# A change to a kernel

A Trainium2 kernel in raw Bass. Each change is traced through the code before it is run; then its result is given, and at the end why.

## The inputs

From the reference program:

~~~python
D_MODEL = 2048
BATCH = 1
SEQ = 256
DEPTH = 1
EPS = 1e-6
HALF_STEP = 0.5
MIX_WIDTH = D_MODEL
A_WIDTH = MIX_WIDTH // 2
A_HEAD_DIM = 128
A_HEADS = A_WIDTH // A_HEAD_DIM
A_CHUNK = 128
B_WIDTH = MIX_WIDTH - A_WIDTH
B_HEAD_DIM = 64
B_HEADS = B_WIDTH // B_HEAD_DIM
B_GROUPS = 2
B_STATE = 128
B_CONV = 4
B_CHUNK = 256
B_CONV_DIM = B_WIDTH + 2 * B_GROUPS * B_STATE
DT_MIN = 0.001
DT_MAX = 0.1
IN_PROJ_DIM = 2 * A_WIDTH + B_WIDTH + B_CONV_DIM + B_HEADS
D_FF = 5504
kernel_name = 'hybrid_gmlp_ssd_macaron_block'
~~~

The reference program's inputs, by name, type and shape:

~~~text
x: float32 [1, 256, 2048]
ffn1_norm_pre: float32 [1, 2048]
ffn1_norm_post: float32 [1, 2048]
ffn1_w_gate: float32 [1, 2048, 5504]
ffn1_w_up: float32 [1, 2048, 5504]
ffn1_w_down: float32 [1, 5504, 2048]
mix_norm_pre: float32 [1, 2048]
mix_norm_post: float32 [1, 2048]
w_in: float32 [1, 2048, 4624]
sgu_norm: float32 [1, 1024]
w_spatial: float32 [1, 8, 128, 128]
b_spatial: float32 [1, 8, 128]
conv_w: float32 [1, 4, 1536]
conv_b: float32 [1, 1536]
dt_bias: float32 [1, 16]
a_log: float32 [1, 16]
d_skip: float32 [1, 16]
ssm_norm: float32 [1, 1024]
w_out: float32 [1, 2048, 2048]
ffn2_norm_pre: float32 [1, 2048]
ffn2_norm_post: float32 [1, 2048]
ffn2_w_gate: float32 [1, 2048, 5504]
ffn2_w_up: float32 [1, 2048, 5504]
ffn2_w_down: float32 [1, 5504, 2048]
~~~

## The kernel

This version passes the check below. Parts that the changes do not touch are left out, as marked.

~~~python
import concourse.bass as bass
from concourse import mybir
from contextlib import ExitStack
F32 = mybir.dt.float32
F32R = mybir.dt.float32r
ACT = mybir.ActivationFunctionType
ALU = mybir.AluOpType
P = 128
EPS = 1e-6
RAW_SLOTS = 4
CHUNK = 16
def hybrid_block(nc, x_in, f1_pre, f1_post, f1_gate, f1_up, f1_down, mix_pre, mix_post, w_in,
                 sgu_norm, w_spatial, b_spatial, conv_w, conv_b, dt_bias, a_log, d_skip, ssm_norm,
                 w_out, f2_pre, f2_post, f2_gate, f2_up, f2_down, out):
    T, D = x_in.shape[1], x_in.shape[2]
    TT = T // P
    KD = D // P
    KF = f1_gate.shape[2] // P
    A_HEADS = w_spatial.shape[1]
    A_WIDTH = A_HEADS * P
    SSM_HEADS = dt_bias.shape[1]
    PAIRS = SSM_HEADS // 2
    B_WIDTH = PAIRS * P
    CONV_TILES = conv_b.shape[1] // P
    TAPS = conv_w.shape[1]
    PAD = TAPS - 1
    GROUPS = (CONV_TILES - PAIRS) // 2
    GROUP_PAIRS = PAIRS // GROUPS
    COL_U, COL_V, COL_Z = 0, A_WIDTH, 2 * A_WIDTH
    COL_CONV = COL_Z + B_WIDTH
    DT_ROW = P - SSM_HEADS
    COL_DT_WINDOW = w_in.shape[2] - P
# ... lines 33 to 35 left out
    W_TILES = 1 + CONV_TILES + A_HEADS + PAIRS + A_HEADS
# ... lines 37 to 47 left out
    PROJ = [("dt", 0, COL_DT_WINDOW)]
    PROJ += [("conv", c, COL_CONV + c * P) for c in range(CONV_TILES)]
    PROJ += [("v", h, COL_V + h * P) for h in range(A_HEADS)]
    PROJ += [("z", q, COL_Z + q * P) for q in range(PAIRS)]
    PROJ += [("u", h, COL_U + h * P) for h in range(A_HEADS)]
# ... lines 53 to 80 stand in the diff
    PARAM_ROWS = [("f1_pre", f1_pre), ("f1_post", f1_post), ("mix_pre", mix_pre), ("mix_post", mix_post),
                  ("f2_pre", f2_pre), ("f2_post", f2_post), ("sgu", sgu_norm), ("ssm", ssm_norm),
# ... lines 83 to 87 left out
    FIRST_ROWS = col
    column["conv_w"] = col
    PARAMS = col + TAPS * CONV_TILES
    assert FIRST_ROWS <= P and TAPS * CONV_TILES <= P
    ctx = ExitStack()
    with ctx:
        at = [(nc.sbuf_base + 31) // 32 * 32]
        def place(name, shape, dtype=F32, offset=None):
            size = 4
            for s in shape[1:]:
                size *= s
            if offset is None:
                offset = at[0]
                at[0] += (size + 31) // 32 * 32
            return nc.alloc_sbuf_tensor_at(name, shape, dtype, offset=offset)
# ... lines 103 to 106 left out
        xg = place("xg", [P, KD, 2 * T], F32R)
# ... lines 108 to 113 left out
        ident = place("ident", [P, P])
        root_table_scratch = place("root_table_scratch", [P, 1])
        ones = place("ones", [P, P])
# ... lines 117 to 131 left out
        x_squares = place("x_squares", [P, KD, T])
        w_rows = place("w_rows", [P, A_HEADS, P])
        assert at[0] <= mixed_end
        decay_group = [place("decay_group0", [P, GROUP_PAIRS, 2, T + P], offset=h_at + 8 * TILE),
                       place("decay_group1", [P, GROUP_PAIRS, 2, T + P], offset=h_at)]
        at[0] = mixed_end
        causal = place("causal", [P, P])
        x_rows = place("x_rows", [P, TT, B_WIDTH])
# ... lines 140 to 146 stand in the diff
        c_state = place("c_state", [P, GROUPS, T])
        proj = place("proj", [P, 2, T])
# ... lines 149 to 152 left out
        u_act = place("u_act", [P, 2, T])
        v_sum = place("v_sum", [P, T])
        y_square = place("y_square", [P, T])
# ... lines 156 to 161 stand in the diff
        a_rows = place("a_rows", [P, SSM_HEADS])
        skip = place("skip", [P, PAIRS])
        dt_raw, dt_abs, dt_exp, dt_one, dt_log, dt_den, dt_zero, dt, dt_a, decay_sum = (
            place(name, HT) for name in ("dt_raw", "dt_abs", "dt_exp", "dt_one", "dt_log", "dt_den",
                                         "dt_zero", "dt", "dt_a", "decay_sum"))
        v_var = place("v_var", [P, TT])
        v_scale = place("v_scale", [P, TT])
        assert at[0] <= h_end, (at[0], h_end)
        x_conv = place("x_conv", [P, PAIRS, T], offset=y_at)
        v_rows = place("v_rows", [P, TT, A_WIDTH], offset=y_at + 4 * PAIRS * T)
# ... lines 172 to 174 left out
        params_nat = place("params_nat", [P, 2, P])
# ... lines 176 to 178 left out
        acc = [psum("acc0", [P, 2, 512]), psum("acc1", [P, 2, 512])]
        bank_turn = psum("bank_turn", [P, 512])
        bank_decay = psum("bank_decay", [P, 512])
        bank_mix = psum("bank_mix", [P, 512])
        bank_sum = psum("bank_sum", [P, 512])
        bank_spread = bank_mix
        bank_gate = bank_decay
        end_banks = [bank_turn, bank_decay, bank_mix, bank_sum]
        def sem(name):
            return ctx.enter_context(nc.semaphore(name))
        raw_loaded = [sem(f"raw_loaded{s}") for s in range(RAW_SLOTS)]
        high_ready, low_ready, high_used, low_used = (
            sem(s) for s in ("high_ready", "low_ready", "high_used", "low_used"))
        low_half_ready, acc_read = sem("low_half_ready"), sem("acc_read")
        scaled_ready, silu_ready, product_ready, h_high_ready, h_ready = (
            sem(s) for s in ("scaled_ready", "silu_ready", "product_ready", "h_high_ready", "h_ready"))
        squares_ready, square_sum_ready = sem("squares_ready"), sem("square_sum_ready")
        row_sums, variance_ready, inverse_ready, root_ready, diag_made, scale_spread = (
            sem(s) for s in ("row_sums", "variance_ready", "inverse_ready", "root_ready", "diag_made",
                             "scale_spread"))
# ... lines 199 to 209 stand in the diff
            sem(s) for s in ("x_turned", "out_turned", "out_copied", "out_copied_act", "stored"))
        mixer_loaded, masks_ready, w_masked = sem("mixer_loaded"), sem("masks_ready"), sem("w_masked")
        proj_ready, conv_started, conv_step, conv_act_ready = (
            sem(s) for s in ("proj_ready", "conv_started", "conv_step", "conv_act_ready"))
        turned, turn_read = sem("turned"), sem("turn_read")
        summed, sum_read = sem("summed"), sem("sum_read")
        gate_summed, gate_read, last_u_ready = sem("gate_summed"), sem("gate_read"), sem("last_u_ready")
        dt_step_dve, dt_step_act, dt_ready, da_ready = (
            sem(s) for s in ("dt_step_dve", "dt_step_act", "dt_ready", "da_ready"))
        diag_ready, decay_spread, decay_clamped, decay_exp, decay_ready, x_dt_ready = (
            sem(s) for s in ("diag_ready", "decay_spread", "decay_clamped", "decay_exp", "decay_ready",
# ... lines 221 to 228 left out
        v_step, v_inverse, v_scale_ready, v_rows_ready = (
            sem(s) for s in ("v_step", "v_inverse", "v_scale_ready", "v_rows_ready"))
        u_ready, ya_step, ya_raw_ready, ya_high_ready, ya_ready = (
            sem(s) for s in ("u_ready", "ya_step", "ya_raw_ready", "ya_high_ready", "ya_ready"))
        block = ctx.enter_context(nc.Block())
        def at_least(eng, s, value):
            if not (isinstance(value, int) and value <= 0):
                eng.wait_ge(s, value)
        def f32(ap):
            return ap.bitcast(F32)
        def spread(ap, shape, *axes):
            for a in axes:
                ap = ap.unsqueeze(a)
            return ap.to_broadcast(shape)
# ... lines 243 to 248 stand in the diff
        def phase(name):
            n0, t0 = first[name]
            return n0, n0 % RAW_SLOTS, t0, t0 % 2
        PRE = {"gate1": 0, "proj": 1, "gate2": 2}
# ... lines 253 to 257 left out
        GROUP = 2
        X_GROUPS = KD // GROUP
        def x_tiles(g):
            return slice(GROUP * g, GROUP * (g + 1))
        @block.sync
        def _(sp):
# ... lines 264 to 267 left out
            def rows(w):
# ... lines 269 to 308 left out
        def _(act):
            def split_high(n, s, blocks):
                s %= RAW_SLOTS
                act.wait_ge(raw_loaded[s], n * 4 + (16 - 4 * s))
                at_least(act, high_used, n - 1)
                at_least(act, low_ready, n - 1)
                act.activation(high[:, s % 2, 0:blocks, :], raw[:, s, 0:blocks, :],
                               ACT.Copy).then_inc(high_ready, 1)
# ... lines 317 to 333 left out
            def result_tile(n_end, t, parity, d, r, gain, split, norm=None):
# ... lines 335 to 341 left out
                act.wait_ge(acc_read, t + 1)
# ... lines 343 to 346 left out
                act.activation(y[:, bass.ds(d, 1), :], total[:].unsqueeze(1), ACT.Copy,
                               scale=gain(d)).then_inc(y_ready, 1)
                if norm is not None and split is not None:
                    split_high(*split)
# ... lines 351 to 363 stand in the diff
                n0, s0, t0, p0 = phase(gate_phase)
                p = PRE[gate_phase]
# ... lines 366 to 375 left out
            def down(which, down_phase, post_name):
                n0, s0, t0, p0 = phase(down_phase)
# ... lines 378 to 389 left out
                with act.Fori(0, KD // 2 - 1) as i:
                    for u in range(2):
                        tile(i * 8 + (n0 + 4 * u), s0, i * 2 + (t0 + u), p0 + u, i * 2 + u,
                             i * 2 + (r0 + u), gain_at, DOWN[0:2])
                for d in (KD - 2, KD - 1):
# ... lines 395 to 410 stand in the diff
            act.dma_start(w_rows[:], w_spatial[0].rearrange("h t s -> t h s")).then_inc(mixer_loaded, 16)
            act.dma_start(b_rows[:].rearrange("p h t -> p (h t)"),
                          b_spatial.rearrange("l h t -> l (h t)").to_broadcast([P, A_HEADS * P])
# ... lines 414 to 420 left out
            def activate(i):
                kind, k, _ = PROJ[i]
# ... lines 423 to 447 left out
            def conv_silu(c):
                act.wait_ge(conv_step, PAD * (c + 1))
                to = (x_conv[:, c, :] if c < PAIRS else b_state[:, c - PAIRS, :]
                      if c < PAIRS + GROUPS else c_state[:, c - PAIRS - GROUPS, :])
                act.activation(to, conv[:], ACT.Silu).then_inc(conv_act_ready, 1)
            def mixer_job(kind, k):
                if kind == "dt_rows":
                    act.wait_ge(turn_read, TURNS.index((kind, k)) + 1)
                    act.activation(dt_abs[:], dt_raw[:], ACT.Abs).then_inc(dt_step_act, 1)
                    act.wait_ge(dt_step_act, 1)
# ... lines 458 to 484 stand in the diff
                                   x_conv[:, qs, :], ACT.Copy).then_inc(yb_high_ready, 1)
                elif kind == "gating":
                    act.wait_ge(ya_raw_ready, k + 1)
                    act.activation(mixed[:, k, 0:T], gated[:], ACT.Copy).then_inc(ya_high_ready, 1)
# ... lines 489 to 503 left out
            n0, s0, t0, p0 = phase("wout")
# ... lines 505 to 521 left out
        def _(dve):
            def split_low(n, s, blocks):
                s %= RAW_SLOTS
                dve.wait_ge(high_ready, n + 1)
                at_least(dve, low_used, n - 1)
                dve.tensor_tensor(low[:, s % 2, 0:blocks, :], raw[:, s, 0:blocks, :],
                                  f32(high[:, s % 2, 0:blocks, :]), ALU.subtract).then_inc(low_ready, 1)
# ... lines 529 to 553 left out
            def scale_diagonal(m):
# ... lines 555 to 560 left out
                for t in range(TT):
                    last = dve.tensor_scalar(scale_diag[:, t, :], ident[:], token_scale[:, t:t + 1], None,
# ... lines 563 to 568 left out
            def scale_y(b, g):
                ys = y[:, x_tiles(g), :]
                dve.tensor_tensor(ys, ys, spread(bank_spread[:, 0:T], [P, GROUP, T], 1),
                                  ALU.mult).then_inc(y_scaled, 1)
# ... lines 573 to 576 left out
            def x_low(p, g):
                for k in range(GROUP * g, GROUP * (g + 1)):
                    dve.wait_ge(xg_high_ready, KD * p + k + 1)
                    dve.scalar_tensor_tensor(xg[:, k, T:2 * T], x[:, k, :], param(GAIN[p], k),
                                             f32(xg[:, k, 0:T]), ALU.mult,
# ... lines 582 to 592 stand in the diff
                                      x_squares[:, 4 * c:4 * c + 4, :], ALU.add
                                      ).then_inc(x_square_sum_ready, 1)
# ... lines 595 to 606 left out
            def ffn(which, gate_phase, down_phase):
                n0, s0, t0, p0 = phase(gate_phase)
# ... lines 609 to 616 left out
                n0, s0, t0, p0 = phase(down_phase)
# ... lines 618 to 626 left out
                with dve.Fori(0, KD // 2 - 1) as i:
                    for u in range(2):
                        tile(i * 8 + (n0 + 4 * u), s0, i * 2 + (t0 + u), p0 + u, i * 2 + (r0 + u),
                             DOWN[0:2])
# ... lines 631 to 653 stand in the diff
            n0, s0, t0, p0 = phase("proj")
            def conv_taps(c):
# ... lines 656 to 666 left out
            def mixer_job(kind, k):
                if kind == "dt_rows":
                    dve.wait_ge(turned, TURNS.index((kind, k)) + 1)
# ... lines 670 to 678 stand in the diff
                    dt_chain(dve.tensor_scalar(dt_zero[:], dt_den[:], 0.0, None, ALU.is_equal))
                    dt_chain(dve.tensor_tensor(dt_den[:], dt_den[:], dt_zero[:], ALU.add))
                    dt_chain(dve.reciprocal(dt_den[:], dt_den[:]))
                elif kind == "dt":
# ... lines 683 to 685 left out
                    dt_chain(dve.tensor_tensor(dt_log[:], dt_log[:], dt_exp[:], ALU.mult))
                    dve.scalar_tensor_tensor(dt[:], dt_raw[:], 0.0, dt_log[:], ALU.max,
                                             ALU.add).then_inc(dt_ready, 1)
# ... lines 689 to 698 stand in the diff
                    dve.tensor_copy(decay_sum[:], sums).then_inc(sum_read, 1)
                elif kind == "scores":
                    dve.wait_ge(summed, SUMS.index((kind, k)) + 1)
                    dve.tensor_tensor(scores[:, k, 0:P], bank_sum[:, 0:P], causal[:], ALU.mult)
                    dve.tensor_copy(scores[:, k, P:T], bank_sum[:, P:T])
                    dve.tensor_tensor(scores[:, k, T:T + P], bank_sum[:, T:T + P], causal[:],
                                      ALU.mult).then_inc(sum_read, 1)
                elif kind == "decay":
                    dve.wait_ge(decay_spread, k + 1)
                    decay = decay_group[k // GROUP_PAIRS][:, k % GROUP_PAIRS]
                    for e in range(2):
                        for t, to, source in ((0, slice(0, T), slice(e * T, (e + 1) * T)),
                                              (1, slice(T, T + P), slice(e * T + P, (e + 1) * T))):
                            last = dve.tensor_scalar(decay[:, e, to], bank_decay[:, source],
# ... lines 713 to 715 left out
                elif kind == "masked":
                    decay = decay_group[k // GROUP_PAIRS][:, k % GROUP_PAIRS]
                    dve.wait_ge(decay_exp, k // 2 + 1)
                    dve.tensor_tensor(decay, decay,
                                      spread(scores[:, k // GROUP_PAIRS, :], [P, 2, T + P], 1),
                                      ALU.mult).then_inc(decay_ready, 1)
                elif kind == "mix":
                    dve.wait_ge(ssm_out, k + 1)
                    dve.scalar_tensor_tensor(x_conv[:, k, :], x_conv[:, k, :], skip[:, k:k + 1],
                                             bank_mix[:, 0:T], ALU.mult, ALU.add).then_inc(ssm_read, 1)
                elif kind == "v_norm":
                    dve.wait_ge(summed, SUMS.index((kind, k)) + 1)
                    dve.tensor_scalar(v_var[:], bank_sum[:, 0:TT], 1.0 / A_WIDTH, EPS, ALU.mult,
# ... lines 729 to 734 stand in the diff
                                          ALU.mult).then_inc(v_rows_ready, 1)
                elif kind == "group_norm":
                    dve.wait_ge(summed, SUMS.index((kind, k)) + 1)
                    dve.tensor_scalar(group_var[:], bank_sum[:, 0:T], 1.0 / (GROUP_PAIRS * P), EPS,
# ... lines 739 to 762 stand in the diff
                                      ALU.subtract).then_inc(ya_ready, 1)
            for i, (kind, k, _) in enumerate(PROJ):
# ... lines 765 to 769 left out
                dve.tensor_tensor(gate_up[:, i % 2, :], acc[accumulator][:, bank, 0:T], low_half[:, 0, :],
                                  ALU.add).then_inc(acc_read, 1)
# ... lines 772 to 786 left out
            n0, s0, t0, p0 = phase("wout")
# ... lines 788 to 800 left out
            for g in range(4):
                dve.wait_ge(out_turned, 2 * g + 1)
                dve.tensor_copy(out_nat[:, 0, g * 512:(g + 1) * 512],
# ... lines 804 to 810 stand in the diff
            pool.affine_select(out=ident[:], in_=ident[:], pattern=[[-1, P]], compare_op=ALU.not_equal,
                               fill=1.0, base=0, channel_multiplier=1).then_inc(consts_ready, 1)
# ... lines 813 to 819 left out
            def add_residual(b):
                for g in range(X_GROUPS):
# ... lines 822 to 833 stand in the diff
            n0, s0, t0, p0 = phase("proj")
            pool.wait_ge(row_sums, 3)
# ... lines 836 to 860 left out
            def square_v(k):
                pool.wait_ge(v_act_ready, k + 1)
                pool.tensor_tensor(v_square[:], v_act[:, k % 2, :], v_act[:, k % 2, :],
                                   ALU.mult).then_inc(v_square_ready, 1)
                pool.wait_ge(v_square_ready, k + 1)
                if k == 0:
                    pool.tensor_copy(v_sum[:], v_square[:]).then_inc(v_sum_ready, 1)
                else:
# ... lines 869 to 877 stand in the diff
                    to = conv_in[:, k % 2, PAD:PAD + T]
                else:
                    if i >= 2 and PROJ[i - 2][0] in ACTIVATED:
                        pool.wait_ge(ACTIVATED[PROJ[i - 2][0]], PROJ[i - 2][1] + 1)
                    to = proj[:, i % 2, :]
                pool.tensor_tensor(to, gate_up[:, i % 2, :], pre_scale[:], ALU.mult).then_inc(proj_ready, 1)
                before, kb, _ = PROJ[i - 1]
# ... lines 885 to 887 left out
                    square_v(kb)
# ... lines 889 to 897 stand in the diff
                        for t in range(TT):
                            rows = x_rows[:, t, q * P:(q + 1) * P].rearrange("p (e d) -> p e d", e=2)
                            pool.tensor_tensor(rows, rows, spread(dt[:, 2 * q:2 * q + 2, t], [P, 2, 64], 2),
                                               ALU.mult).then_inc(x_dt_ready, 1)
# ... lines 902 to 907 left out
        def _(pe):
            def chunk(n, s, blocks, moving, k0, bank, start, stop, order=None, wait_for=None,
                      between=None):
                order = order or list(range(blocks))
                pe.wait_ge(high_ready, n + 1)
                for b in order:
                    if wait_for is not None:
                        wait_for(k0 + b)
                    last = pe.matmul(bank, high[:, s % 2, b, :], moving[:, k0 + b, :],
                                     start=start and b == order[0], stop=False)
                last.then_inc(high_used, 1)
                if between is not None:
                    between()
                pe.wait_ge(low_ready, n + 1)
                for b in order:
                    last = pe.matmul(bank[:, 0:T], low[:, s % 2, b, :], moving[:, k0 + b, 0:T],
                                     start=False, stop=stop and b == order[-1])
                last.then_inc(low_used, 1)
            def first_chunks(n, s, p, banks):
                pe.wait_ge(high_ready, n + 2)
                pe.wait_ge(low_ready, n + 2)
                for k in range(KD):
                    pe.wait_ge(xg_ready, KD * p + k + 1)
                    ends = k == KD - 1
                    for c in range(2):
                        last = pe.matmul(banks[c], high[:, (s + c) % 2, k, :], xg[:, k, :],
                                         start=(k == 0), stop=False)
                        if ends:
                            last.then_inc(high_used, 1)
                    for c in range(2):
                        last = pe.matmul(banks[c][:, 0:T], low[:, (s + c) % 2, k, :], xg[:, k, 0:T],
                                         start=False, stop=ends)
                        if ends:
                            last.then_inc(low_used, 1)
# ... lines 942 to 963 left out
            def hidden_tile(n, s, t, parity, norm=None):
# ... lines 965 to 970 left out
                chunk(n + 1, s + 1, KD, xg, 0, bank[:, 1, :], True, True)
            def ffn(which, gate_phase, down_phase):
# ... lines 973 to 979 stand in the diff
                    for u in (1, 2):
                        hidden_tile(i * 4 + (n0 + 2 * u), s0 + 2 * u, i * 2 + (t0 + u), p0 + u)
                for j in REST:
                    hidden_tile(n0 + 2 * j, s0 + 2 * j, t0 + j, p0 + j)
                n0, s0, t0, p0 = phase(down_phase)
# ... lines 985 to 990 left out
                with pe.Fori(0, KD // 2) as i:
                    for u in range(2):
                        tile(i * 8 + (n0 + 4 * u), i * 2 + (t0 + u), p0 + u)
                post_norm(2 * which)
            def transpose(to, source):
# ... lines 996 to 1010 stand in the diff
                                         x_nat[:, t, (GROUP * g + k) * P:(GROUP * g + k + 1) * P])
                last.then_inc(x_turned, 1)
# ... lines 1013 to 1019 stand in the diff
                    pe.wait_ge(variance_ready, 3)
                else:
                    pe.wait_ge(sum_read, n)
# ... lines 1023 to 1029 stand in the diff
                    elif kind == "x_rows":
                        pe.wait_ge(conv_act_ready, k + 1)
                        source = x_conv[:, k, :]
                    else:
# ... lines 1034 to 1046 stand in the diff
                    pe.wait_ge(da_ready, 1)
                    pe.wait_ge(masks_ready, 3)
# ... lines 1049 to 1053 left out
                elif kind == "scores":
                    sum_begins(job)
                    pe.wait_ge(conv_act_ready, CONV_TILES)
                    pe.matmul(bank_sum[:, 0:T], b_state[:, k, 0:P], c_state[:, k, :], start=True, stop=True)
                    pe.matmul(bank_sum[:, T:T + P], b_state[:, k, P:T], c_state[:, k, P:T], start=True,
                              stop=True).then_inc(summed, 1)
# ... lines 1060 to 1066 stand in the diff
                    pe.wait_ge(decay_ready, k + 1)
                    pe.wait_ge(x_dt_ready, TT * (k + 1))
                    at_least(pe, ssm_read, k)
                    for e in range(2):
                        rows, head = slice(64 * e, 64 * e + 64), slice(k * P + 64 * e, k * P + 64 * e + 64)
                        pe.matmul(bank_mix[rows, 0:T], x_rows[:, 0, head], decay[:, e, 0:T], start=True,
                                  stop=False)
                        last = pe.matmul(bank_mix[rows, P:T], x_rows[:, 1, head], decay[:, e, T:T + P],
                                         start=False, stop=True)
                    last.then_inc(ssm_out, 1)
                elif kind == "v_norm":
                    sum_begins(job)
                    pe.wait_ge(v_sum_ready, A_HEADS)
                    for t in range(TT):
                        last = pe.matmul(bank_sum[:, t:t + 1], v_sum[:, t * P:(t + 1) * P], ones[:, 0:1],
                                         start=True, stop=True)
                    last.then_inc(summed, 1)
                elif kind == "group_norm":
                    sum_begins(job)
# ... lines 1086 to 1092 stand in the diff
                    else:
                        pe.wait_ge(gate_read, k)
                    for c in range(TT):
                        last = pe.matmul(bank_gate[:, c * P:(c + 1) * P], v_rows[:, c, k * P:(k + 1) * P],
                                         w_cols[:, k, :], start=True, stop=True)
                    last.then_inc(gate_summed, 1)
            n0, s0, t0, p0 = phase("proj")
            pe.wait_ge(acc_read, t0)
            def bank_of(i):
                accumulator, bank = proj_acc(i)
                return acc[accumulator][:, bank, :]
            first_chunks(n0, s0, 1, [bank_of(0), bank_of(1)])
            for i in range(W_TILES):
                if i > 1:
                    pe.wait_ge(acc_read, t0 + i - 3)
                    chunk(n0 + i, s0 + i, KD, xg, 0, bank_of(i), True, True,
                          between=(lambda: pre_sums(1)) if i == 2 else None)
                    if i == 2:
                        spread_scale(2)
                for job in JOBS[i]:
                    mixer_job(*job)
            n0, s0, t0, p0 = phase("wout")
            order = list(range(A_HEADS, KD)) + list(range(A_HEADS))
            def mixed_ready(k):
                if k == order[0]:
                    pe.wait_ge(yb_ready, GROUPS)
                if k == 0:
                    pe.wait_ge(ya_ready, A_HEADS - 1)
                if k == A_HEADS - 1:
                    pe.wait_ge(ya_ready, A_HEADS)
            with pe.Fori(0, KD // 4) as i:
                for u in range(4):
                    at_least(pe, acc_read, i * 4 + (t0 + u - 1))
                    chunk(i * 4 + (n0 + u), s0 + u, KD, mixed, 0, acc[(p0 + u) % 2][:, 0, :], True, True,
                          order=order, wait_for=mixed_ready)
# ... lines 1128 to 1134 stand in the diff
                        pe.wait_ge(y_scaled, 3 * X_GROUPS)
                    if n == 3:
# ... lines 1137 to 1139 left out
                    for k in range(4):
                        last = transpose(end_banks[n % 4][:, k * P:(k + 1) * P],
                                         x[:, 4 * g + k, t * P:(t + 1) * P])
                    last.then_inc(out_turned, 1)
# ... lines 1144 to 1147 left out
def kernel(**inputs):
# ... lines 1149 to 1157 left out
    shape = inputs["x"].shape
# ... lines 1159 to 1162 left out
~~~

## The check

Each version is built for the chip and then run in the instruction-level simulator with its race detector on. The run must end, and the outputs must be finite and agree with the reference within bounds. A version can fail by a data race, a semaphore race, a deadlock, NaN or inf, wrong values, a read of memory that it has not written, or a refusal by the build. The simulator fills memory that was never written with NaN and refuses most reads of bytes that still belong to an earlier tile.

## Change 1, to the kernel above

~~~diff
--- before.py
+++ after.py
@@ -53,28 +53,35 @@
     AT = {(kind, index): i for i, (kind, index, _) in enumerate(PROJ)}
     JOBS = {i: [] for i in range(W_TILES)}
     JOBS[3] += [("dt_rows", 0)]
-    JOBS[4] += [("spatial_w", 0), ("dt_log", 0)]
-    JOBS[5] += [("spatial_w", 1)]
+    JOBS[4] += [("dt_plus_one", 0)]
+    JOBS[5] += [("dt_log", 0)]
     JOBS[6] += [("dt", 0)]
-    JOBS[7] += [("decay_sum", 0)]
+    JOBS[8] += [("decay_sum", 0)]
     for c in range(PAIRS):
         JOBS[AT["conv", c] + 5] += [("x_rows", c)]
+    V_NORM_AT = AT["v", A_HEADS - 1] + 2
     for h in range(A_HEADS):
         JOBS[AT["v", h] + 1] += [("v_rows", h)]
-        JOBS[AT["u", h]] += [("gating", h)]
+        JOBS[AT["u", h]] += [("gate_sum", h)]
+        JOBS[min(AT["u", h] + 1, W_TILES - 1)] += [("gating", h)]
+        if h % 2 == 1:
+            JOBS[V_NORM_AT + h // 2] += [("spatial_w", h // 2)]
+    for step in range(3):
+        JOBS[V_NORM_AT + step] += [(("v_norm", "v_root", "v_scale")[step], 0)]
     SCORES_AT = AT["conv", CONV_TILES - 1] + 2
     for g in range(GROUPS):
         JOBS[SCORES_AT + g] += [("scores", g)]
-        JOBS[AT["z", (g + 1) * GROUP_PAIRS - 1] + 2] += [("group_norm", g)]
-    JOBS[AT["v", A_HEADS - 1] + 2] += [("v_norm", 0)]
+        for step in range(3):
+            JOBS[AT["z", (g + 1) * GROUP_PAIRS - 1] + 2 + step] += [
+                (("group_norm", "group_root", "group_low")[step], g)]
     for q in range(PAIRS):
-        diag_at = 7 + 3 * (q // 2) + q % 2
+        diag_at = 8 + 3 * (q // 2) + q % 2
         JOBS[diag_at] += [("diag", q)]
-        JOBS[diag_at + 1] += [("decay", q)]
+        JOBS[diag_at + 2] += [("decay", q)]
         if q % 2 == 1:
-            JOBS[diag_at + 2] += [("decay_exp", q // 2)]
-        JOBS[SCORES_AT + 1 + q] += [("masked", q)]
-        JOBS[SCORES_AT + 2 + q] += [("mix", q)]
+            JOBS[diag_at + 3] += [("decay_exp", q // 2)]
+        JOBS[SCORES_AT + 2 + q] += [("masked", q)]
+        JOBS[SCORES_AT + 4 + q] += [("mix", q)]
     JOB_ORDER = [job for i in range(W_TILES) for job in JOBS[i]]
     TURNS = [j for j in JOB_ORDER if j[0] in ("dt_rows", "spatial_w", "x_rows", "v_rows")]
     SUMS = [j for j in JOB_ORDER if j[0] in ("decay_sum", "scores", "v_norm", "group_norm")]
@@ -140,7 +147,7 @@
         w_cols = place("w_cols", [P, A_HEADS, P])
         b_rows = place("b_rows", [P, A_HEADS, P])
         scores = place("scores", [P, GROUPS, T + P])
-        diag = place("diag", [P, 2, TT, P])
+        diag = place("diag", [P, 2, 2, TT, P])
         conv_in = place("conv_in", [P, 2, T + 8])
         conv = place("conv", [P, T])
         b_state = place("b_state", [P, GROUPS, T])
@@ -156,6 +163,7 @@
         y_sum = place("y_sum", [P, GROUPS, T])
         group_var = place("group_var", [P, T])
         group_scale = place("group_scale", [P, T])
+        gate = place("gate", [P, 2, T])
         gated = place("gated", [P, T])
         HT = [P, SSM_HEADS, TT]
         dt_bias_rows = place("dt_bias_rows", [P, SSM_HEADS])
@@ -199,11 +207,12 @@
         pre_scale_ready = sem("pre_scale_ready")
         y_ready, y_scaled, x_ready = sem("y_ready"), sem("y_scaled"), sem("x_ready")
         xg_high_ready, xg_ready = sem("xg_high_ready"), sem("xg_ready")
-        x_squares_ready, last_squares_ready, x_square_sum_ready = (
-            sem(s) for s in ("x_squares_ready", "last_squares_ready", "x_square_sum_ready"))
+        x_squares_ready, pool_squares_ready, x_square_sum_ready = (
+            sem(s) for s in ("x_squares_ready", "pool_squares_ready", "x_square_sum_ready"))
+        x_copied_dve, x_copied_act = sem("x_copied_dve"), sem("x_copied_act")
         x_loaded = [sem(f"x_loaded{q}") for q in range(4)]
-        consts_ready, params_cleared, params_loaded, params_turned, params_ready = (
-            sem(s) for s in ("consts_ready", "params_cleared", "params_loaded",
+        consts_ready, params_loaded, params_turned, params_ready = (
+            sem(s) for s in ("consts_ready", "params_loaded",
                              "params_turned", "params_ready"))
         root_table = sem("root_table")
         x_turned, out_turned, out_copied, out_copied_act, stored = (
@@ -243,6 +252,9 @@
         def proj_acc(i):
             last = W_TILES - 1
             return (phase("proj")[3] + last + last // 2 - i // 2) % 2, i % 2
+        def turn_half(job):
+            half = TURNS.index(job) % 2
+            return bank_turn[:, half * 2 * P:(half + 1) * 2 * P]
         def param(name, index):
             c = column[name] + index
             return params[:, c:c + 1]
@@ -351,13 +363,29 @@
             def root(m, scale):
                 act.wait_ge(inverse_ready, m + 1)
                 act.activation(token_scale[:], token_inverse[:], ACT.Sqrt, scale=scale).then_inc(root_ready, 1)
+            def copy_input(g):
+                if g == 0:
+                    act.wait_ge(params_ready, 1)
+                if g % 2 == 1:
+                    act.wait_ge(x_turned, g + 1)
+                    act.activation(x[:, x_tiles(g), :],
+                                   end_banks[g % 4][:].rearrange("p (k t) -> p k t", k=GROUP),
+                                   ACT.Copy).then_inc(x_copied_act, 1)
+                    act.wait_ge(x_copied_act, g // 2 + 1)
+                else:
+                    act.wait_ge(x_copied_dve, g // 2 + 1)
             def pre_norm(p):
                 for g in range(X_GROUPS):
-                    act.wait_ge(x_ready, X_GROUPS * p + g + 1)
+                    if p == 0:
+                        copy_input(g)
+                    else:
+                        act.wait_ge(x_ready, X_GROUPS * (p - 1) + g + 1)
                     for k in range(GROUP * g, GROUP * (g + 1)):
                         act.activation(xg[:, k, 0:T], x[:, k, :], ACT.Copy,
                                        scale=param(GAIN[p], k)).then_inc(xg_high_ready, 1)
-                    if 0 < g:
+                    if p == 0 and g >= X_GROUPS - 2:
+                        split_high(g - (X_GROUPS - 2), g - (X_GROUPS - 2), CHUNK)
+                    if p > 0 and g > 0:
                         act.activation(x_squares[:, x_tiles(g - 1), :], x[:, x_tiles(g - 1), :],
                                        ACT.Square).then_inc(x_squares_ready, 1)
             def ffn(which, gate_phase, down_phase, post_name):
@@ -395,16 +423,12 @@
                     after = DOWN[0:2] if d < KD - 1 else None if which == 1 else [CHUNK, CHUNK]
                     tile(n0 + 4 * d, s0, t0 + d, p0 + d, d, r0 + d, gain_at, after,
                          (b, POST[b][2]) if d == KD - 1 else None)
-            act.wait_ge(params_cleared, 1)
             for name, vector in PARAM_ROWS:
                 c, rows = column[name], vector.shape[1] // P
                 act.dma_start(params_nat[c:c + rows, 0, :],
                               vector[0].rearrange("(j p) -> j p", p=P)).then_inc(params_loaded, 16)
             act.dma_start(params_nat[0:TAPS * CONV_TILES, 1, :],
                           conv_w[0].rearrange("k (j p) -> (k j) p", p=P)).then_inc(params_loaded, 16)
-            split_high(0, 0, CHUNK)
-            split_high(1, 1, CHUNK)
-            act.wait_ge(params_ready, 1)
             ffn(0, "gate1", "down1", "f1_post")
             pre_norm(1)
             n0, s0, t0, p0 = phase("proj")
@@ -458,27 +482,28 @@
                     act.activation(dt_exp[:], dt_abs[:], ACT.Exp, scale=-1.0).then_inc(dt_step_act, 1)
                     act.wait_ge(mixer_loaded, 6 * 16)
                     act.activation(a_rows[:], a_rows[:], ACT.Exp).then_inc(dt_step_act, 1)
-                elif kind == "dt":
+                elif kind == "dt_log":
                     act.wait_ge(dt_step_dve, 1)
                     act.activation(dt_log[:], dt_one[:], ACT.Ln).then_inc(dt_step_act, 1)
-                elif kind in ("x_rows", "v_rows"):
-                    n = TURNS.index((kind, k))
-                    act.wait_ge(turned, n + 1)
-                    to = x_rows if kind == "x_rows" else v_rows
-                    act.activation(to[:, :, k * P:(k + 1) * P],
-                                   bank_turn[:, 0:TT * P].rearrange("p (t d) -> p t d", t=TT),
+                elif kind in ("x_rows", "v_rows", "spatial_w"):
+                    act.wait_ge(turned, TURNS.index((kind, k)) + 1)
+                    to = (x_rows[:, :, k * P:(k + 1) * P] if kind == "x_rows" else
+                          v_rows[:, :, k * P:(k + 1) * P] if kind == "v_rows" else
+                          w_cols[:, 2 * k:2 * k + 2, :])
+                    act.activation(to, turn_half((kind, k)).rearrange("p (t d) -> p t d", t=2),
                                    ACT.Copy).then_inc(turn_read, 1)
                 elif kind == "decay_exp":
                     act.wait_ge(decay_clamped, 2 * k + 2)
                     pairs = decay_group[2 * k // GROUP_PAIRS]
                     q = 2 * k % GROUP_PAIRS
                     act.activation(pairs[:, q:q + 2], pairs[:, q:q + 2], ACT.Exp).then_inc(decay_exp, 1)
-                elif kind == "v_norm":
+                elif kind == "v_root":
                     act.wait_ge(v_inverse, 1)
                     act.activation(v_scale[:], v_var[:], ACT.Sqrt).then_inc(v_scale_ready, 1)
-                elif kind == "group_norm":
+                elif kind == "group_root":
                     act.wait_ge(group_inverse, k + 1)
                     act.activation(group_scale[:], group_var[:], ACT.Sqrt).then_inc(group_scale_ready, 1)
+                elif kind == "group_low":
                     act.wait_ge(yb_normed, GROUP_PAIRS * (k + 1))
                     qs = slice(k * GROUP_PAIRS, (k + 1) * GROUP_PAIRS)
                     act.activation(mixed[:, PAIRS + k * GROUP_PAIRS:PAIRS + (k + 1) * GROUP_PAIRS, 0:T],
@@ -582,11 +607,13 @@
                                              ALU.subtract).then_inc(xg_ready, 1)
             def add_squares(p):
                 for c in range(1, 4):
-                    if c < 3:
-                        dve.wait_ge(x_squares_ready, (X_GROUPS - 1) * p + 2 * c + 2)
+                    if p == 0:
+                        dve.wait_ge(pool_squares_ready, 2 * c + 2)
+                    elif c < 3:
+                        dve.wait_ge(x_squares_ready, (X_GROUPS - 1) * (p - 1) + 2 * c + 2)
                     else:
-                        dve.wait_ge(x_squares_ready, (X_GROUPS - 1) * (p + 1))
-                        dve.wait_ge(last_squares_ready, p + 1)
+                        dve.wait_ge(x_squares_ready, (X_GROUPS - 1) * p)
+                        dve.wait_ge(pool_squares_ready, X_GROUPS + p)
                     if c > 1:
                         dve.wait_ge(x_square_sum_ready, 3 * p + c - 1)
                     dve.tensor_tensor(x_squares[:, 0:4, :], x_squares[:, 0:4, :],
@@ -631,23 +658,21 @@
                 for d in (KD - 2, KD - 1):
                     after = DOWN[0:2] if d < KD - 1 else None if which == 1 else [CHUNK, CHUNK]
                     tile(n0 + 4 * d, s0, t0 + d, p0 + d, r0 + d, after, d == KD - 1)
-            split_low(0, 0, CHUNK)
-            split_low(1, 1, CHUNK)
             dve.wait_ge(params_turned, 1)
             dve.tensor_copy(params[:, 0:FIRST_ROWS], bank_sum[:, 0:FIRST_ROWS])
             dve.tensor_copy(params[:, FIRST_ROWS:PARAMS],
                             bank_sum[:, P:P + PARAMS - FIRST_ROWS]).then_inc(params_ready, 1)
+            dve.wait_ge(params_ready, 1)
             for g in range(X_GROUPS):
-                dve.wait_ge(x_turned, g + 1)
-                dve.tensor_copy(x[:, x_tiles(g), :],
-                                end_banks[g % 4][:].rearrange("p (k t) -> p k t", k=GROUP)
-                                ).then_inc(x_ready, 1)
-                if g == 0:
-                    dve.wait_ge(params_ready, 1)
-                dve.wait_ge(x_ready, g + 1)
-                if g > 0:
-                    x_low(0, g - 1)
-            x_low(0, X_GROUPS - 1)
+                if g % 2 == 0:
+                    dve.wait_ge(x_turned, g + 1)
+                    dve.tensor_copy(x[:, x_tiles(g), :],
+                                    end_banks[g % 4][:].rearrange("p (k t) -> p k t", k=GROUP)
+                                    ).then_inc(x_copied_dve, 1)
+                    dve.wait_ge(x_copied_dve, g // 2 + 1)
+                x_low(0, g)
+            split_low(0, 0, CHUNK)
+            split_low(1, 1, CHUNK)
             add_squares(0)
             ffn(0, "gate1", "down1")
             update(0)
@@ -670,9 +695,9 @@
                     dve.wait_ge(mixer_loaded, 6 * 16)
                     dve.tensor_tensor(
                         dt_raw[:],
-                        bank_turn[:, 0:TT * P].rearrange("p (t d) -> p d t", t=TT)[:, DT_ROW:P, :],
+                        turn_half((kind, k)).rearrange("p (t d) -> p d t", t=TT)[:, DT_ROW:P, :],
                         spread(dt_bias_rows[:], HT, 2), ALU.add).then_inc(turn_read, 1)
-                elif kind == "dt_log":
+                elif kind == "dt_plus_one":
                     dve.wait_ge(dt_step_act, 2)
                     dt_chain(dve.tensor_scalar(dt_one[:], dt_exp[:], 1.0, None, ALU.add))
                     dt_chain(dve.tensor_scalar(dt_den[:], dt_one[:], -1.0, None, ALU.add))
@@ -689,10 +714,6 @@
                     dve.wait_ge(dt_ready, 1)
                     dve.scalar_tensor_tensor(dt_a[:], dt[:], -1.0, spread(a_rows[:], HT, 2), ALU.mult,
                                              ALU.mult).then_inc(da_ready, 1)
-                elif kind == "spatial_w":
-                    dve.wait_ge(turned, TURNS.index((kind, k)) + 1)
-                    dve.tensor_copy(w_cols[:, 4 * k:4 * k + 4, :],
-                                    bank_turn[:].rearrange("p (h t) -> p h t", h=4)).then_inc(turn_read, 1)
                 elif kind == "decay_sum":
                     dve.wait_ge(summed, SUMS.index((kind, k)) + 1)
                     sums = bank_sum[:, 0:TT * SSM_HEADS].rearrange("p (t h) -> p h t", t=TT)
@@ -729,6 +750,7 @@
                                       ALU.add).then_inc(sum_read, 1)
                     dve.wait_ge(sum_read, SUMS.index((kind, k)) + 1)
                     dve.reciprocal(v_var[:], v_var[:]).then_inc(v_inverse, 1)
+                elif kind == "v_scale":
                     dve.wait_ge(v_scale_ready, 1)
                     for t in range(TT):
                         dve.tensor_scalar(v_rows[:, t, :], v_rows[:, t, :], v_scale[:, t:t + 1], None,
@@ -739,24 +761,28 @@
                                       ALU.mult, ALU.add).then_inc(sum_read, 1)
                     dve.wait_ge(sum_read, SUMS.index((kind, k)) + 1)
                     dve.reciprocal(group_var[:], group_var[:]).then_inc(group_inverse, 1)
+                elif kind == "group_root":
                     dve.wait_ge(group_scale_ready, k + 1)
                     for q in range(k * GROUP_PAIRS, (k + 1) * GROUP_PAIRS):
                         dve.scalar_tensor_tensor(x_conv[:, q, :], x_conv[:, q, :], param("ssm", q),
                                                  group_scale[:], ALU.mult, ALU.mult).then_inc(yb_normed, 1)
+                elif kind == "group_low":
                     dve.wait_ge(yb_high_ready, k + 1)
                     qs = slice(k * GROUP_PAIRS, (k + 1) * GROUP_PAIRS)
                     ks = slice(A_HEADS + k * GROUP_PAIRS, A_HEADS + (k + 1) * GROUP_PAIRS)
                     dve.tensor_tensor(mixed[:, ks, T:2 * T], x_conv[:, qs, :], f32(mixed[:, ks, 0:T]),
                                       ALU.subtract).then_inc(yb_ready, 1)
-                elif kind == "gating":
+                elif kind == "gate_sum":
                     dve.wait_ge(gate_summed, k + 1)
-                    at_least(dve, ya_ready, k)
-                    dve.tensor_tensor(gated[:].rearrange("p (c t) -> p c t", c=TT),
+                    at_least(dve, ya_raw_ready, k - 1)
+                    dve.tensor_tensor(gate[:, k % 2, :].rearrange("p (c t) -> p c t", c=TT),
                                       bank_gate[:, 0:T].rearrange("p (c t) -> p c t", c=TT),
                                       spread(b_rows[:, k, :], [P, TT, P], 1), ALU.add).then_inc(gate_read, 1)
+                elif kind == "gating":
                     dve.wait_ge(gate_read, k + 1)
                     dve.wait_ge(u_ready, k + 1)
-                    dve.tensor_tensor(gated[:], gated[:], u_act[:, k % 2, :],
+                    at_least(dve, ya_ready, k)
+                    dve.tensor_tensor(gated[:], gate[:, k % 2, :], u_act[:, k % 2, :],
                                       ALU.mult).then_inc(ya_raw_ready, 1)
                     dve.wait_ge(ya_high_ready, k + 1)
                     dve.tensor_tensor(mixed[:, k, T:2 * T], gated[:], f32(mixed[:, k, 0:T]),
@@ -804,7 +830,6 @@
                                 end_banks[(2 * g) % 4][:]).then_inc(out_copied, 1)
         @block.gpsimd
         def _(pool):
-            pool.memset(params_nat[:], 0.0).then_inc(params_cleared, 1)
             pool.memset(ones[:], 1.0).then_inc(consts_ready, 1)
             pool.memset(ident[:], 0.0).then_inc(consts_ready, 1)
             pool.wait_ge(consts_ready, 2)
@@ -822,12 +847,15 @@
                     pool.wait_ge(y_scaled, X_GROUPS * b + g + 1)
                     xs = x[:, x_tiles(g), :]
                     pool.tensor_tensor(xs, xs, y[:, x_tiles(g), :], ALU.add).then_inc(x_ready, 1)
+            def group_squares(g):
+                xs = x[:, x_tiles(g), :]
+                pool.tensor_tensor(x_squares[:, x_tiles(g), :], xs, xs, ALU.mult).then_inc(pool_squares_ready, 1)
             def last_squares(p):
-                pool.wait_ge(x_ready, X_GROUPS * (p + 1))
-                xs = x[:, x_tiles(X_GROUPS - 1), :]
-                pool.tensor_tensor(x_squares[:, x_tiles(X_GROUPS - 1), :], xs, xs,
-                                   ALU.mult).then_inc(last_squares_ready, 1)
-            last_squares(0)
+                pool.wait_ge(x_ready, X_GROUPS * p)
+                group_squares(X_GROUPS - 1)
+            for g in range(X_GROUPS):
+                pool.wait_ge((x_copied_dve, x_copied_act)[g % 2], g // 2 + 1)
+                group_squares(g)
             sum_squares(0)
             add_residual(0)
             last_squares(1)
@@ -869,9 +897,7 @@
                     pool.tensor_tensor(v_sum[:], v_sum[:], v_square[:], ALU.add).then_inc(v_sum_ready, 1)
                 pool.wait_ge(v_sum_ready, k + 1)
             ACTIVATED = {"v": v_act_ready, "z": z_ready, "u": u_ready}
-            for i, (kind, k, _) in enumerate(PROJ):
-                if i == W_TILES - 1:
-                    break
+            for i, (kind, k, _) in enumerate(PROJ[:-1]):
                 pool.wait_ge(acc_read, t0 + i + 1)
                 if kind == "conv":
                     at_least(pool, conv_step, PAD * (k - 1))
@@ -889,9 +915,9 @@
                 for job, q in JOBS[i]:
                     if job == "diag":
                         pool.wait_ge(sum_read, SUMS.index(("decay_sum", 0)) + 1)
-                        at_least(pool, decay_spread, q)
+                        at_least(pool, decay_spread, q - 1)
                         shape = [P, 2, TT, P]
-                        pool.tensor_tensor(diag[:], spread(ident[:], shape, 1, 1),
+                        pool.tensor_tensor(diag[:, q % 2], spread(ident[:], shape, 1, 1),
                                            spread(decay_sum[:, 2 * q:2 * q + 2, :], shape, 3),
                                            ALU.mult).then_inc(diag_ready, 1)
                         pool.wait_ge(turn_read, TURNS.index(("x_rows", q)) + 1)
@@ -973,7 +999,12 @@
                 n0, s0, t0, p0 = phase(gate_phase)
                 p = PRE[gate_phase]
                 at_least(pe, acc_read, t0 - 1)
-                first_chunks(n0, s0, p, [acc[p0][:, 0, :], acc[p0][:, 1, :]])
+                if p == 0:
+                    for c in range(2):
+                        chunk(n0 + c, s0 + c, KD, xg, 0, acc[p0][:, c, :], True, True,
+                              wait_for=lambda k: pe.wait_ge(xg_ready, k + 1))
+                else:
+                    first_chunks(n0, s0, p, [acc[p0][:, 0, :], acc[p0][:, 1, :]])
                 hidden_tile(n0 + 2, s0 + 2, t0 + 1, p0 + 1, norm=p)
                 hidden_tile(n0 + 4, s0 + 4, t0 + 2, p0 + 2)
                 with pe.Fori(1, PAIR_ROUNDS) as i:
@@ -996,15 +1027,17 @@
                 return pe.transpose(to, source, ident[:])
             pe.wait_ge(consts_ready, 3)
             pe.wait_ge(params_loaded, 16 * (len(PARAM_ROWS) + 1))
-            for r in range(2):
-                last = transpose(bank_sum[:, r * P:(r + 1) * P], params_nat[:, r, :])
+            for r, rows in ((0, FIRST_ROWS), (1, PARAMS - FIRST_ROWS)):
+                last = pe.transpose(bank_sum[:, r * P:r * P + rows], params_nat[0:rows, r, :],
+                                    ident[0:rows, 0:rows])
             last.then_inc(params_turned, 1)
             for g in range(X_GROUPS):
                 if g % 2 == 0:
                     pe.wait_ge(x_loaded[g // 2], 16)
                 if g == 3:
                     pe.wait_ge(params_ready, 1)
-                at_least(pe, x_ready, g - 3)
+                if g >= 4:
+                    pe.wait_ge((x_copied_dve, x_copied_act)[g % 2], (g - 4) // 2 + 1)
                 for k in range(GROUP):
                     for t in range(TT):
                         last = transpose(end_banks[g % 4][:, k * T + t * P:k * T + (t + 1) * P],
@@ -1013,7 +1046,8 @@
             ffn(0, "gate1", "down1")
             def turn_begins(job):
                 n = TURNS.index(job)
-                at_least(pe, turn_read, n)
+                at_least(pe, turn_read, n - 1)
+                return turn_half(job)
             def sum_begins(job):
                 n = SUMS.index(job)
                 if n == 0:
@@ -1023,7 +1057,7 @@
             def mixer_job(kind, k):
                 job = (kind, k)
                 if kind in ("dt_rows", "x_rows", "v_rows"):
-                    turn_begins(job)
+                    to = turn_begins(job)
                     if kind == "dt_rows":
                         pe.wait_ge(proj_ready, 1)
                         source = proj[:, 0, :]
@@ -1034,13 +1068,13 @@
                         pe.wait_ge(v_gain_ready, k + 1)
                         source = v_gain[:, k % 2, :]
                     for t in range(TT):
-                        last = transpose(bank_turn[:, t * P:(t + 1) * P], source[:, t * P:(t + 1) * P])
+                        last = transpose(to[:, t * P:(t + 1) * P], source[:, t * P:(t + 1) * P])
                     last.then_inc(turned, 1)
                 elif kind == "spatial_w":
-                    turn_begins(job)
+                    to = turn_begins(job)
                     pe.wait_ge(w_masked, 1)
-                    for a in range(4):
-                        last = transpose(bank_turn[:, a * P:(a + 1) * P], w_rows[:, 4 * k + a, :])
+                    for a in range(2):
+                        last = transpose(to[:, a * P:(a + 1) * P], w_rows[:, 2 * k + a, :])
                     last.then_inc(turned, 1)
                 elif kind == "decay_sum":
                     sum_begins(job)
@@ -1060,7 +1094,7 @@
                 elif kind == "decay":
                     pe.wait_ge(diag_ready, k + 1)
                     at_least(pe, decay_clamped, k)
-                    pe.matmul(bank_decay[:], ones[:], diag[:].rearrange("p e t l -> p (e t l)"),
+                    pe.matmul(bank_decay[:], ones[:], diag[:, k % 2].rearrange("p e t l -> p (e t l)"),
                               start=True, stop=True).then_inc(decay_spread, 1)
                 elif kind == "mix":
                     decay = decay_group[k // GROUP_PAIRS][:, k % GROUP_PAIRS]
@@ -1086,7 +1120,7 @@
                     pe.wait_ge(y_sum_ready, GROUP_PAIRS * (k + 1))
                     pe.matmul(bank_sum[:, 0:T], ones[:], y_sum[:, k, :], start=True,
                               stop=True).then_inc(summed, 1)
-                elif kind == "gating":
+                elif kind == "gate_sum":
                     pe.wait_ge(v_rows_ready, TT)
                     if k == 0:
                         pe.wait_ge(decay_clamped, PAIRS)
@@ -1128,7 +1162,7 @@
             post_norm(1)
             ffn(1, "gate2", "down2")
             for g in range(4):
-                pe.wait_ge(x_ready, 3 * X_GROUPS + 2 * (g + 1))
+                pe.wait_ge(x_ready, 2 * X_GROUPS + 2 * (g + 1))
                 for t in range(TT):
                     n = 2 * g + t
                     if n == 2:
~~~

### Trace

1. Hunks in order.
- Schedule: dt jobs moved; `spatial_w` becomes 4 jobs of 2 heads after the v tiles; `gate_sum`/`gating`, `v_norm`/`v_root`/`v_scale` and `group_norm`/`group_root`/`group_low` split; diag, decay, masked, mix shifted.
- `diag` gets two slots; new `gate` [P,2,T].
- Semaphores: `pool_squares_ready`, `x_copied_dve`, `x_copied_act` added; `params_cleared` removed.
- `turn_half`: turn n uses columns `(n%2)*256` to `+256` of `bank_turn`.
- ACT: `copy_input` copies odd groups from `end_banks`; first `split_high` calls move into `pre_norm(0)`; mixer jobs read `turn_half`, now also for `w_cols`.
- DVE: `add_squares` counts; even groups copied; `dt_raw` reads `turn_half`; split jobs.
- Pool: `params_nat` memset removed; `group_squares`; `diag[:, q % 2]`, wait `decay_spread >= q - 1`.
- PE: `chunk` for gate1; param transposes limited to `rows`; `turn_begins` waits `turn_read >= n - 1`; final `x_ready` base 2*X_GROUPS.

2. Constants. T=256, TT=2, KD=16, X_GROUPS=8, A_HEADS=8, PAIRS=8, CONV_TILES=12, GROUPS=2, GROUP_PAIRS=4, W_TILES=37. PROJ: dt 0, conv 1-12, v 13-20, z 21-28, u 29-36. V_NORM_AT=22, SCORES_AT=14. x_rows c sits in JOBS[6+c], v_rows h in JOBS[14+h], spatial_w in 22-25. TURNS: dt_rows n=0, x_rows n=1..8, v_rows n=9..16, spatial_w n=17..20.

3. Parameters. PE transposes `params_nat[0:rows, r, :]` into `bank_sum[:, r*P:r*P+rows]`, with 48 rows for r=1. The DMAs write `c:c+rows` per vector and `0:48`. Whether the columns tile 0..FIRST_ROWS without a gap is set in left-out lines. DVE copies exactly `0:FIRST_ROWS` and `P:P+48`, the written columns. `end_banks[3]` is `bank_sum`; `if g == 3: pe.wait_ge(params_ready, 1)` holds the overwrite until the copies finish.

4. Input copy. PE group g writes `end_banks[g%4]`. For g=4 it waits `x_copied_dve >= 1` (group 0, same bank); g=5 `x_copied_act >= 1` (group 1); g=6 dve >= 2; g=7 act >= 2 (group 3). Parity fixes the reader: banks 0 and 2 DVE, banks 1 and 3 ACT. `x_low(0, 1)` reads x[2:4], written by ACT; it waits `xg_high_ready >= 3`, and ACT issues that activation after `act.wait_ge(x_copied_act, 1)`. Deadlock? DVE copies group 2 after `x_low(0,1)`, which needs ACT's group 1, which waits `x_turned >= 2` and stands behind ACT's waits `params_ready >= 1` and `x_copied_dve >= 1`, both given by DVE before `x_low(0,1)`. No cycle forms.

5. Counts. Pool squares 8 groups, so `pool_squares_ready` is 8, then 9 and 10 from `last_squares(1)`, `(2)`; DVE waits 4, 6, 8 for p=0 and `8 + p` later. `x_squares_ready` for p=1 reaches 7; waits are 4, 6, 7. `x_ready` now counts only `add_residual`: b=0 gives 8, b=1 16, b=2 24; final waits 18..24 and ACT's `8*(p-1)+g+1` agree. Left-out waits on `x_ready` are not traced.

6. First chunks. ACT runs `split_high(0,0)` after g=6 and `(1,1)` after g=7; `high_used >= n-1` and `low_ready >= n-1` are skipped for n ≤ 1. DVE's `split_low(0)` follows `x_low(0,7)`; PE's `chunk(0)` needs `high_ready >= 1`, `xg_ready` up to 16, then `low_ready >= 1`. All are reachable in that order.

7. `bank_turn`: can TensorE write one half while another engine reads the other? `bank_turn = psum("bank_turn", [P, 512])` is 512 fp32, 2 KiB per partition, one bank. Both halves lie in it, on all 128 partitions. The removed wait was `at_least(pe, turn_read, n)`: turn n-1 read out. The new one is `n - 1`: only turn n-2.
- n=1 (x_rows 0, JOBS[6]): no `turn_read` wait. It waits `conv_act_ready >= 1`; ACT's dt_rows job waits `turn_read >= 1` at i=3, so this is ordered if `conv_silu(0)` comes later, which left-out lines decide.
- n=17 (spatial_w 0, JOBS[22], columns 256:512): waits `turn_read >= 16`, the read of n=15, and `w_masked >= 1`, set long before. The read of n=16 (v_rows 7, columns 0:256) is ACT's copy in JOBS[21].
What else does PE wait on before n=17? `acc_read >= t0+19` is DVE's evacuation of tile 18; DVE's jobs up to there wait on ACT only for early work (`decay_exp`, dt steps). `high_ready >= n0+23` for chunk 22 comes from ACT. For that `split_high` to follow ACT's copy of n=16, it would sit behind `turned >= 17`, which PE gives only after chunk 21; the ACT loop is left out, and the slot waits `high_used >= n-1` are written so the split runs a chunk ahead. JOBS[22] is [spatial_w 0, v_norm, masked 6, mix 4], so spatial_w is first and no job wait precedes it. The printed lines contain no order between the n=17 transposes and the n=16 read.
- n=18, 19, 20 repeat this: spatial_w 1 waits `turn_read >= 17`, while ACT may be copying n=17 from the other half. `mix` in between waits on DVE and Pool semaphores only.
The Trainium skill, page PSUM — Partial Sum Buffer, states that a TensorE write and a ScalarE read on one bank × quadrant collide even at disjoint columns, and that PSUM must be guarded by bank, not by address. The halving guards by address. This is a bank conflict.

8. `turn_read` has two incrementers: DVE for n=0, ACT for the rest. ACT's wait `turn_read >= 1` in its dt_rows job precedes all its own increments, so value 1 is DVE's. Closed.

9. `diag` slots. diag_at = 8, 9, 11, 12, ... 17, 18; decay two later. Pool diag 2 (slot 0) waits `decay_spread >= 1`, the matmul that read slot 0. Pool also waits `turn_read >= q+2`: x_rows q at 6+q, earlier than diag_at+2 on PE. decay 7 at 20, decay_exp 3 at 21, masked 6 at 22; masked 0 at 16 needs decay_exp 0 at 12. No backward wait.

10. Gating. `gate_sum` k at 29+k, `gating` k at 30+k; JOBS[36] is [gating 6, gate_sum 7, gating 7]. `gate[:, k%2]` is rewritten after `ya_raw_ready >= k-1`, the reader k-2. `gated` is rewritten after `ya_ready >= k`, which follows ACT's copy through `ya_high_ready`. Is `w_cols` ready? ACT copies it at 22-25; gate_sum waits `v_rows_ready` (v_scale, 24, behind ACT's v_root at 23), which covers spatial_w 0 and 1 by queue position only; heads 4-7 depend on later `high_ready` waits in unseen lines. `u_act[:, k%2]` reuse also depends on left-out waits. Possible further races, not shown.

11. Norms. group 0: 26, 27, 28; group 1: 30, 31, 32. `group_var` is rewritten at 30 after DVE's `group_scale_ready >= 1` at 27. SBUF growth is 2 KiB plus 2 KiB against `h_end`; the total cannot be formed.

12. Weighing. Counts and the start-up path close. The halved `bank_turn` leaves TensorE writes and ScalarE reads of one bank unordered by any printed line, clearest at turns 17-20, and this comes before the gating doubts of step 10. The remaining uncertainty is whether the unseen ACT loop orders them through `high_ready`. The forecast is a data race in the form of a PSUM bank conflict on `bank_turn`.

Verdict before the run: it fails with a data race (chance of passing: 30 in 100).

### Result

The version failed with a data race.

~~~text
PsumBankConflict: PSUM bank conflict (core 0): PE WRITE(bank_turn) and the earlier Activation READ(bank_turn) both use PSUM bank 4, partitions 0-31, and nothing orders them: the earlier instruction is Activation instruction #422 and engine PE is only synchronized with Activation instructions through #415.
Prior Instruction I-941 : ACT Activation wait:S[turned]>=2 out=[dt.float32@x_rows_73_set:[[2048, 128], [1024, 2], [1, 128]]] in=[dt.float32@bank_turn_set+256:[[512, 128], [1, 256]], 0, 1, 0] func=ActivationFunctionType.Copy  update:S[turn_read]++1
Current Instruction I-4701 :  PE Matmult wait:S[conv_act_ready]>=2 out=[dt.float32@bank_turn_set:[[512, 128], [1, 128]]] in=[dt.float32@ident_59_set:[[128, 128], [1, 128]], dt.float32@x_conv_110_set+256:[[2048, 128], [1, 128]]] start_tensor_calc=True stop_tensor_calc=True is_transpose=True tile_size=(128, 128) tile_position=(0, 0) 
~~~

## Trying a fix

Step 7 found it, at earlier turns: PE I-4701 writes turn 2 at `bank_turn` column 0; ACT I-941 (#422) reads turn 1 at +256. PE knows ACT through #415. `n - 1` must become `n`. Separately, late `spatial_w` reads `w_rows` under, likely, `decay_group0`; place it above.

~~~diff
--- before.py
+++ after.py
@@ -138,5 +138,5 @@
         at[0] = h_at + 6 * TILE
         x_squares = place("x_squares", [P, KD, T])
-        w_rows = place("w_rows", [P, A_HEADS, P])
+        w_rows = place("w_rows", [P, A_HEADS, P], offset=mixed_end - 4 * A_HEADS * P)
         assert at[0] <= mixed_end
         decay_group = [place("decay_group0", [P, GROUP_PAIRS, 2, T + P], offset=h_at + 8 * TILE),
@@ -1047,5 +1047,5 @@
             def turn_begins(job):
                 n = TURNS.index(job)
-                at_least(pe, turn_read, n - 1)
+                at_least(pe, turn_read, n)
                 return turn_half(job)
             def sum_begins(job):
~~~

Each turn now waits for the previous turn's read, whichever half it used, so no TensorE write meets a read in that bank. Turns stand one per projection tile, and the preceding read needs nothing later from PE, so no deadlock shows. `w_rows` takes the last 4 KiB before `mixed_end`, above `x_squares` and, if a tile is 2 KiB, just above `decay_group0`. Left-out waits on `u_act` and `w_cols` remain the main risk. Chance of passing: 68 in 100.

The patched version passed the check.

The run confirms that `turn_read, n` closes the conflict; the patched version was not run on a chip. That order is what one shared bank needs, so the fault is cured, but the two halves no longer let a transpose overlap the previous read. Keeping that overlap would need a second bank. The `w_rows` move rests on left-out addresses: no run tested it alone, and none shows that it was needed. The try's own premise speaks against it. With a 2 KiB tile the old `w_rows` began at `h_at` + 6 tiles + 16 KiB of `x_squares`, which is `h_at` + 28 KiB. `decay_group0` ends there (8 tiles + 12 KiB), so the two did not overlap and "under, likely, `decay_group0`" is false. If `mixed_end` is then `h_at` + 32 KiB, the patch leaves `w_rows` where it was.

## Why change 1 failed

The deciding rule is from the Trainium skill, page PSUM — Partial Sum Buffer: two engines on one bank × quadrant collide even at disjoint columns. Before the change `at_least(pe, turn_read, n)` made each transpose follow the previous read. By that page a chip is harmed when the accesses overlap in time: status 1004 and wrong read data (not run).

The trace in hindsight. Step 7 decided it. One detail of it is false: the `q` loop appends `mix` 4 before `masked` 6, so JOBS[22] is [spatial_w 0, v_norm, mix 4, masked 6]. `spatial_w` still comes first, so the argument stands. Step 7 jumped from n=1 to n=17 and missed the reported pair, so the pairs step 12 called clearest are not the first met.

The doubt of step 12 is settled for the reported pair: `high_ready` does not order it. Steps 3, 5, 7, 10 and 11 rested partly on left-out lines. If the left-out loops run each engine's jobs in the order of `JOBS`, step 10 is false in saying that heads 4-7 of `w_cols` depend on `high_ready`, and the try's risk on `w_cols` falls too. PE's `gate_sum` 2 waits `gate_read >= 2`. DVE gives that count in `gate_sum` 1, which JOBS[30] places after `gating` 0 with its wait `ya_high_ready >= 1`. ACT gives that in its own `gating` 0, behind all its `w_cols` copies. The `u_act` doubt concerns lines that the patch leaves alone. The simulator reported no race on `u_act` in the patched version.

To carry over. When a change double-buffers a PSUM tensor and lowers the writer's wait from n to n - 1, check that the two slots lie in different banks or quadrants, or that another wait still orders the two engines, since two column halves of a [128, 512] fp32 tensor are one bank. Test the first consecutive pair of uses that the lowered wait leaves open.
